# A change to a kernel

A Trainium2 kernel in Tile. Each change is traced through the code before it is run; then its result is given, and at the end why.

## The inputs

From the reference program:

~~~python
D_MODEL = 1024
BATCH = 1
SEQ = 512
DEPTH = 2
N_A = DEPTH // 2
N_B = DEPTH - N_A
HEAD_DIM = 64
MEM_LEN = 256
N_MEM_HEADS = 4
MEM_WIDTH = N_MEM_HEADS * HEAD_DIM
MIX_WIDTH = D_MODEL - MEM_WIDTH
CONV_CH = MIX_WIDTH
CONV_WIDTH = 31
N_FOX_HEADS = MIX_WIDTH // HEAD_DIM
D_FF = 2816
FFN_CONV_WIDTH = 3
BLOCK_Q = 128
RMS_EPS = 1e-6
LN_EPS = 1e-5
GRID_W = 64
CHUNK = 128
Q_BLOCK = 128
D_A = D_MODEL // 2
H_A = 8
HD_A = D_A // H_A
D_B = D_MODEL // 2
H_B = D_B // HEAD_DIM
KV_HEADS = 2
Q_PER_KV = H_B // KV_HEADS
D_KV = KV_HEADS * HEAD_DIM
ROPE_AXIS_DIM = HEAD_DIM // 2
ROPE_THETA = 10000.0
EPS = 1e-6
SPLITS = (D_A, D_A, D_A, D_B, D_KV, D_KV, D_B)
D_IN = sum(SPLITS)
D_MIX = D_A + D_B
_drawn_inputs = setup_inputs
def setup_inputs(seed=0):
    out = dict(first_inputs(seed))
    for name, value in second_inputs(seed + 1).items():
        if name != "x":
            out[name + "_2"] = value
    return out
def setup_inputs(seed=0):
    import zlib
    import numpy as np
    out = dict(_drawn_inputs(seed))
    spreads = {}
    factors = {'ln_b': 2.724, 'g_mem': 6.029, 'ln_a_b_2': 3.948, 'q_norm_g_2': 8.0, 'k_norm_g_2': 8.0}
    for name, (base, spread) in spreads.items():
        noise = np.random.default_rng([zlib.crc32(name.encode()), seed]).standard_normal(out[name].shape)
        drawn = base * np.exp(spread * noise) if base else spread * noise
        out[name] = __import__('jax').numpy.asarray(drawn.astype(out[name].dtype))
    for name, factor in factors.items():
        out[name] = (out[name] * factor).astype(out[name].dtype)
    return out
~~~

## The kernel

This version passes the check below. Parts that the changes do not touch are left out, as marked.

~~~python
from collections import deque
from contextlib import ExitStack
import concourse.bass as bass
import concourse.tile as tile
from concourse import mybir
from concourse._compat import with_exitstack
F32 = mybir.dt.float32
F32R = mybir.dt.float32r
I32 = mybir.dt.int32
AF = mybir.ActivationFunctionType
ALU = mybir.AluOpType
AX = mybir.AxisListType
ENG = mybir.EngineType
S = 512
D = 1024
KD = 8
MEM = 256
DFF = 2816
NP = DFF // 128
CH = 768
TAPS = 31
PE_TAPS = 12
RMS_EPS = 1e-6
LN_EPS = 1e-5
GROUPS = [list(range(0, 6)), list(range(6, 12)), list(range(12, 17)), list(range(17, 22))]
def ffn_steps():
    steps, todo = [], []
    for g, pairs in enumerate(GROUPS):
        for n, i in enumerate(pairs):
            steps.append(("pair", i))
            if n >= 1:
                steps += todo[:3]
                todo = todo[3:]
        steps += todo
        todo = [("down", g, m) for m in range(8)]
    return steps + todo
def weight_plan():
    plan = []
    def add(*names, cols=1024):
        plan.extend((n, cols) for n in names)
    for i in range(6):
        add(f"ga.{i}", f"gg.{i}")
    for l in range(2):
        add(f"mk{l}.0", f"mk{l}.1")
    add(*[f"mv.{c}" for c in range(4)])
    add("qm0.0", "qm0.1")
    for l in range(2):
        if l == 1:
            add("qm1.0", "qm1.1")
            add(*[f"q.{t}" for t in range(6)])
            add("f")
            add(*[f"va.{c}" for c in range(4)])
            add(*[f"vb.{c}" for c in range(2)])
            add(*[f"k.{t}" for t in range(6)])
        add(*[f"o{l}.{m}" for m in range(8)])
        for st in ffn_steps():
            if st[0] == "pair":
                add(f"ug{l}.{st[1]}", f"uv{l}.{st[1]}")
            else:
                add(f"dn{l}.{st[1]}.{st[2]}", cols=128 * len(GROUPS[st[1]]))
    for l in range(2):
        add(f"bk{l}")
        add(*[f"bq{l}.{t}" for t in range(4)])
        add(*[f"bw{l}.{c}" for c in range(4)])
        add(f"bv{l}", f"bh{l}.0", f"bh{l}.1", f"bh{l}.2", f"ws{l}", f"bh{l}.3")
        add(*[f"bu{l}.{t}" for t in range(4)])
        add(*[f"bg{l}.{t}" for t in range(4)])
        add(*[f"bo{l}.{m}" for m in range(8)])
    offs, at = {}, 0
    for name, cols in plan:
        offs[name] = (at, cols)
        at += 128 * cols
    return plan, offs, at
PLAN, OFFS, WTOTAL = weight_plan()
ORDER = [n for n, _ in PLAN]
PCOLS = [
    ("g_mix", 16), ("b_glu", 12), ("w_dw_a", 6 * TAPS), ("b_dw_a", 6), ("ln_g", 6), ("ln_b", 6),
    ("g_kv", 8), ("b_f", 1), ("g_mem", 8), ("g_ffn", 16), ("w_dw_f", 2 * 44 * 3), ("b_dw_f", 88),
    ("g_final", 8), ("pre_g", 16), ("post_g", 16), ("qn", 2), ("kn", 2), ("onehot", 12), ("sel", 2),
    ("lng2", 8), ("lnb2", 8),
]
POFF, _at = {}, 0
for _n, _w in PCOLS:
    POFF[_n] = (_at, _w)
    _at += _w
PTOTAL = _at
OPB = 40
@with_exitstack
def two_blocks_kernel(ctx: ExitStack, tc: tile.TileContext, xT, memT, wflat, params, ident_d, mask_d,
                      rope, sbrow, pgrow, out):
    nc = tc.nc
    V, A, G, T = nc.vector, nc.scalar, nc.gpsimd, nc.tensor
    gp = ctx.enter_context(tc.tile_pool(name="gp", bufs=1))
    pp = ctx.enter_context(tc.tile_pool(name="pp", bufs=1, space=bass.MemoryType.PSUM))
    def op(dt=F32R, n="op"):
        return gp.tile([128, 512], dt, tag="op", name=n, bufs=OPB)
    def ps(tag, bufs):
        return pp.tile([128, 512], F32, tag=tag, name=tag, bufs=bufs)
    def ps_mm():
        return ps("mm", 4)
    def ps_s():
        return ps("s", 2)
    def ps_t():
        return ps("t", 2)
    def small(shape, n, bufs=4):
        return gp.tile(shape, F32, tag=n, name=n, bufs=bufs)
    prm = gp.tile([128, PTOTAL], F32, name="prm")
    ident = gp.tile([128, 128], F32, name="ident")
    identr = gp.tile([128, 128], F32R, name="identr")
    maskr = gp.tile([128, 128], F32R, name="maskr")
    mraw = op(F32, "mraw")[:, :128]
    ones = gp.tile([128, 128], F32, name="ones")
    onesr = gp.tile([128, 128], F32R, name="onesr")
    gfp = gp.tile([128, 8], F32, name="gfp")
    qg8 = gp.tile([128, 2], F32, name="qg8")
    x = [gp.tile([128, S], F32, name=f"x{k}") for k in range(KD)]
    def P(name, i=0, w=1):
        o = POFF[name][0] + i
        return prm[:, o:o + w]
    def tt(o, a, b, f):
        V.tensor_tensor(out=o, in0=a, in1=b, op=f)
    def stt(o, a, s, b, f0, f1):
        V.scalar_tensor_tensor(out=o, in0=a, scalar=s, in1=b, op0=f0, op1=f1)
    def ts(o, a, s1, f0, s2=None, f1=None):
        if f1 is None:
            V.tensor_scalar(out=o, in0=a, scalar1=s1, scalar2=None, op0=f0)
        else:
            V.tensor_scalar(out=o, in0=a, scalar1=s1, scalar2=s2, op0=f0, op1=f1)
    def act(o, a, f, **k):
        A.activation(out=o, in_=a, func=f, **k)
    def f32(ap):
        return ap.bitcast(F32)
    def mm(o, l, r, start, stop):
        T.matmul(out=o, lhsT=l, rhs=r, start=start, stop=stop)
    def mm3(o, lh, ll, rh, rl, start, stop):
        mm(o, lh, rh, start, False)
        mm(o, lh, rl, False, False)
        mm(o, ll, rh, False, stop)
    clock = [0]
    delayed = []
    back = deque()
    def later(n, fn):
        delayed.append((clock[0] + n, fn))
    def tick():
        clock[0] += 1
        while delayed and min(d[0] for d in delayed) <= clock[0]:
            i = min(range(len(delayed)), key=lambda j: delayed[j][0])
            delayed.pop(i)[1]()
        if back:
            back.popleft()()
    def flush():
        while delayed:
            i = min(range(len(delayed)), key=lambda j: delayed[j][0])
            delayed.pop(i)[1]()
    def drain():
        while back or delayed:
            tick()
    def run(gen, n=None):
        for _ in gen:
            tick()
            if n is not None:
                n -= 1
                if n == 0:
                    return False
        return True
    def chain(gens):
        for g in gens:
            yield from g
    def split(src, hi, lo, n=0):
        A.copy(hi, src)
        if n:
            later(n, lambda: tt(lo, src, f32(hi), ALU.subtract))
        else:
            tt(lo, src, f32(hi), ALU.subtract)
    def split_scaled(src, s, hi, lo, n=0):
        act(hi, src, AF.Copy, scale=s)
        if n:
            later(n, lambda: stt(lo, src, s, f32(hi), ALU.mult, ALU.subtract))
        else:
            stt(lo, src, s, f32(hi), ALU.mult, ALU.subtract)
    wat = {"dma": 0, "split": 0}
    raws, parts = {}, {}
    def wdma_to(i):
        while wat["dma"] <= min(i, len(ORDER) - 1):
            n = wat["dma"]
            off, c = OFFS[ORDER[n]]
            raws[n] = gp.tile([128, 1024], F32, tag="wraw", name="wraw", bufs=2)
            nc.sync.dma_start(out=raws[n][:, :c], in_=wflat[off:off + 128 * c].rearrange("(p c) -> p c", p=128))
            wat["dma"] += 1
    def wsplit_to(i):
        while wat["split"] <= min(i, len(ORDER) - 1):
            n = wat["split"]
            wdma_to(n)
            c = OFFS[ORDER[n]][1]
            raw = raws.pop(n)
            hi = gp.tile([128, 1024], F32R, tag="whi", name="whi", bufs=3)
            lo = gp.tile([128, 1024], F32R, tag="wlo", name="wlo", bufs=3)
            split(raw[:, :c], hi[:, :c], lo[:, :c])
            parts[n] = hi, lo
            wat["split"] += 1
            wdma_to(n + 2)
    def weights(name):
        i = ORDER.index(name)
        wsplit_to(i)
        return i, parts.pop(i)
    def mt(name, ops, evac, ks=None):
        i, (hi, lo) = weights(name)
        o = ps_mm()
        n = len(ops)
        w = ops[0][0].shape[-1]
        for e, k in enumerate(ks or range(n)):
            c = slice(k * 128, (k + 1) * 128)
            mm3(o[:, :w], hi[:, c], lo[:, c], ops[k][0], ops[k][1], e == 0, e == n - 1)
            if e == 1:
                wsplit_to(i + 2)
            yield
        evac(o)
    def mts(names, ops, evacs):
        ws = []
        for n in names:
            i, w = weights(n)
            ws.append(w)
        os = [ps_mm() for _ in names]
        for k in range(KD):
            c = slice(k * 128, (k + 1) * 128)
            for (hi, lo), o in zip(ws, os):
                mm3(o, hi[:, c], lo[:, c], ops[k][0], ops[k][1], k == 0, k == KD - 1)
            yield
        wsplit_to(i + 2)
        for e, o in zip(evacs, os):
            e(o)
    def token_major(names, ops, width, per, evac):
        nb = ops[0][0].shape[-1] // 128
        os = [ps_mm() for _ in range(nb)]
        for c, n in enumerate(names):
            i, (hi, lo) = weights(n)
            for kk in range(per):
                k = c * per + kk
                w = slice(kk * width, (kk + 1) * width)
                for t in range(nb):
                    b = slice(t * 128, (t + 1) * 128)
                    mm3(os[t][:, :width], ops[k][0][:, b], ops[k][1][:, b], hi[:, w], lo[:, w],
                        k == 0, k == KD - 1)
                    if kk == 0 and t == 1:
                        wsplit_to(i + 2)
                    yield
        for t in range(nb):
            evac(t, os[t])
    def colsum(srcs, rhs, w=1):
        nb = srcs[0].shape[-1] // 128
        o = ps_t()
        ov = o[:, :nb * len(srcs) * w].rearrange("p (b s w) -> p b s w", b=nb, w=w)
        for s, src in enumerate(srcs):
            for b in range(nb):
                mm(ov[:, b, s, :], src[:, b * 128:(b + 1) * 128], rhs, True, True)
        return ov
    def rsqrt(o, v):
        n = v.shape[-1]
        i = gp.tile([128, 40], I32, tag="rsi", name="rsi", bufs=1)[:, :n]
        t = gp.tile([128, 40], F32, tag="rst", name="rst", bufs=1)[:, :n]
        ts(i, v.bitcast(I32), 1, ALU.logical_shift_right)
        ts(o.bitcast(I32), i, -1.0, ALU.mult, float(0x5F3759DF), ALU.add)
        for _ in range(3):
            tt(t, o, o, ALU.mult)
            stt(t, t, -0.5, v, ALU.mult, ALU.mult)
            stt(o, t, 1.5, o, ALU.add, ALU.mult)
    def spread_a(r, w=128):
        nb = r.shape[1]
        R = gp.tile([128, 4, 128], F32, tag="spread", name="spread", bufs=1)
        V.tensor_copy(R[:, :nb, :].rearrange("p b (g w) -> p b g w", w=w),
                      r.unsqueeze(3).to_broadcast([128, nb, 128 // w, w]))
        return R, nb
    def spread_b(Rn, dst):
        R, nb = Rn
        o = ps_t()
        for b in range(nb):
            T.transpose(out=o[:, b * 128:(b + 1) * 128], in_=R[:, b, :], identity=ident)
        A.copy(dst, o[:, :nb * 128])
    def rb_tile():
        return gp.tile([128, S], F32, tag="rb", name="rb", bufs=1)
    class Sq:
        def __init__(self, n=S, tag="ss"):
            self.ss = gp.tile([128, n], F32, tag=tag, name=tag, bufs=1)
            self.n = n
            self.first = True
        def add(self, src, n=0, **k):
            if self.first:
                act(self.ss, src, AF.Square, **k)
                self.first = False
                return
            q = gp.tile([128, S], F32, tag="sq", name="sq", bufs=2)[:, :self.n]
            act(q, src, AF.Square, **k)
            if n:
                later(n, lambda: tt(self.ss, self.ss, q, ALU.add))
            else:
                tt(self.ss, self.ss, q, ALU.add)
    class Norm:
        def __init__(self, sq, d=D, eps=RMS_EPS):
            self.sq, self.d, self.eps = sq, d, eps
        def a(self):
            c = colsum([self.sq.ss], ones[:, 0:1])[:, :, 0, 0]
            n = c.shape[-1]
            v = small([128, 4], "var")
            self.r = small([128, 4], "rs4")
            ts(v[:, :n], c, 1.0 / self.d, ALU.mult, self.eps, ALU.add)
            rsqrt(self.r[:, :n], v[:, :n])
            self.R = spread_a(self.r[:, :n].unsqueeze(2))
        def b(self, dst=None):
            self.rb = rb_tile() if dst is None else dst
            spread_b(self.R, self.rb)
    def feed(k, gname, gi, sq=None, h=None, n=0):
        h = h or (op(), op())
        split_scaled(x[k], P(gname, gi + k), h[0], h[1], n)
        if sq is not None:
            sq.add(x[k], n)
        return h
    def residual(hs, sq, gname, gi):
        def done(m, o):
            tt(x[m], x[m], o, ALU.add)
            hs.append(feed(m, gname, gi, sq, None, 1))
        return done
    HALVES = ((slice(0, 64), slice(64, 128)), (slice(64, 128), slice(0, 64)))
    def stack_hi(src, tiles, dup):
        for hh, (r, o) in enumerate(HALVES):
            t = tiles[2 * hh] if dup else tiles[hh]
            A.copy(t[r], src[r])
            if dup:
                A.copy(t[o], src[r])
    def stack_lo(src, tiles, dup):
        for hh, (r, o) in enumerate(HALVES):
            if dup:
                h, l = tiles[2 * hh], tiles[2 * hh + 1]
                tt(l[r], src[r], f32(h[r]), ALU.subtract)
                A.copy(l[o], f32(l[r]))
            else:
                t = tiles[hh]
                tt(t[o], src[r], f32(t[r]), ALU.subtract)
    class Pair:
        def __init__(self, wp, prep, nks, value, mask, sink):
            self.wp, self.prep, self.nks, self.value, self.mask, self.sink = wp, prep, nks, value, mask, sink
            self.nj = nks[-1] // 128
            self.scale = None
    class Head:
        def __init__(self, pair, hh):
            self.pair, self.hh = pair, hh
        def begin(self):
            p = self.pair
            if self.hh == 0:
                p.sums = small([128, 8], "sums", 3)
            self.p = [None] * 4
        def scores(self, i):
            p = self.pair
            nk = p.nks[i]
            self.s = ps_s()
            q = slice(i * 128, (i + 1) * 128)
            terms = p.terms[self.hh]
            for a, (st, mv) in enumerate(terms):
                mm(self.s[:, :nk], st[:, q], mv[:, :nk], a == 0, a == len(terms) - 1 and not p.mask)
            if p.mask:
                mm(self.s[:, nk - 128:nk], identr, maskr, False, True)
        def maxima(self, i):
            nk = self.pair.nks[i]
            self.nm = small([128, 1], "nmx")
            V.reduce_max(out=self.nm, in_=self.s[:, :nk], axis=AX.X, negate=True)
            if self.pair.scale:
                tt(self.nm, self.nm, self.pair.scale(self.hh, i), ALU.mult)
        def exps(self, i):
            p = self.pair
            nk = p.nks[i]
            self.p[i] = p.wp.tile([128, nk], F32, tag=f"p{i}", name=f"p{i}", bufs=2)
            c = 4 * self.hh + i
            scale = p.scale(self.hh, i) if p.scale else 1.0
            act(self.p[i], self.s[:, :nk], AF.Exp, bias=self.nm, scale=scale, accum_out=p.sums[:, c:c + 1])
        def order(self, i):
            return i
        def first(self, j):
            return next(i for i, nk in enumerate(self.pair.nks) if nk > j * 128)
        def turn(self, j):
            i0 = self.first(j)
            self.t = ps_t()
            for i in range(i0, 4):
                T.transpose(out=self.t[:, (i - i0) * 128:(i - i0 + 1) * 128],
                            in_=self.p[i][:, j * 128:(j + 1) * 128], identity=ident)
        def turn_hi(self, j):
            w = (4 - self.first(j)) * 128
            self.th = self.pair.wp.tile([128, w], F32R, tag=f"th{j}", name=f"th{j}", bufs=1)
            A.copy(self.th, self.t[:, :w])
        def turn_lo(self, j):
            w = (4 - self.first(j)) * 128
            self.tl = self.pair.wp.tile([128, w], F32R, tag=f"tl{j}", name=f"tl{j}", bufs=1)
            tt(self.tl, self.t[:, :w], f32(self.th), ALU.subtract)
            self.turned = self.th, self.tl
        def product(self, j):
            if j == 0:
                self.o = ps_mm()
            vh, vl = self.pair.value(j)
            mm3(self.o[:, self.first(j) * 128:], vh, vl, self.turned[0], self.turned[1],
                j == 0, j == self.pair.nj - 1)
        def finish(self):
            p = self.pair
            r = HALVES[self.hh][0]
            if self.hh == 0:
                p.on = p.wp.tile([128, S], F32, tag="on", name="on", bufs=1)
            tt(p.on[r], self.o[r], p.rb[r], ALU.mult)
            if self.hh == 1:
                p.sink(p.on)
        def sums_a(self):
            p = self.pair
            ri = small([128, 8], "rinv", 2)
            V.reciprocal(out=ri, in_=p.sums)
            p.R = spread_a(ri.rearrange("p (h b) -> p b h", h=2), 64)
        def sums_b(self):
            p = self.pair
            p.rb = p.wp.tile([128, S], F32, tag="arb", name="arb", bufs=1)
            spread_b(p.R, p.rb)
    LAG = 0
    def attention(pairs, fill):
        heads = [Head(p, hh) for p in pairs for hh in range(2)]
        def at(g):
            return (heads[g // 4], g % 4) if 0 <= g < 4 * len(heads) else (None, 0)
        for g in range(4 * len(heads) + LAG + 5):
            a, i = at(g)
            b, j = at(g - 4 - LAG)
            c, k = at(g - 5 - LAG)
            if a:
                if i == 0:
                    a.begin()
                a.scores(a.order(i))
            t = b and j < b.pair.nj
            if t:
                b.turn(b.order(j))
            if c and k < c.pair.nj:
                c.product(c.order(k))
            if a:
                a.maxima(a.order(i))
            if t:
                b.turn_hi(b.order(j))
            if a:
                a.exps(a.order(i))
            if t:
                b.turn_lo(b.order(j))
            if b and b.hh == 1:
                if j == 0:
                    b.sums_a()
                if j == 1:
                    b.sums_b()
                if j == 2:
                    heads[(g - 4 - LAG) // 4 - 1].finish()
            fill(g // 4, g % 4)
            if c and c.hh == 1 and k == 3:
                c.finish()
    def mem_attention(wp, qs, ks, vs, outs, qd_tile):
        pairs = []
        for t in range(2):
            def value(j, t=t):
                c = slice(j * 256 + t * 128, j * 256 + (t + 1) * 128)
                return vs[0][:, c], vs[1][:, c]
            def sink(on, t=t):
                outs[t] = (op(), op())
                split(on, outs[t][0], outs[t][1], 1)
            p = Pair(wp, None, [256] * 4, value, False, sink)
            def prep(p=p, t=t):
                qd = [qd_tile() for _ in range(4)]
                stack_hi(qs[t], qd, True)
                stack_lo(qs[t], qd, True)
                p.terms = [[(qd[2 * hh + a], ks[t][:, hh * 256:(hh + 1) * 256]) for a in range(2)]
                           for hh in range(2)]
            p.prep = prep
            pairs.append(p)
        return pairs
    ln0 = ExitStack()
    wp = ln0.enter_context(tc.tile_pool(name="l0", bufs=1, reuse_waits="tile"))
# ... lines 473 to 498 left out
    mrb = wp.tile([128, MEM], F32, name="mrb")
    dwh = wp.tile([128, 6 * TAPS], F32R, name="dwh")
    dwl = wp.tile([128, 6 * TAPS], F32, name="dwl")
    def mem_feed(c):
        hi, lo = op(), op()
        for a in range(2):
            cs = slice(a * MEM, (a + 1) * MEM)
            m_sq.add(mem_raw[c][:, cs])
            split_scaled(mem_raw[c][:, cs], P("g_mem", 2 * c + a), hi[:, cs], lo[:, cs])
            mem_ops.append((hi[:, cs], lo[:, cs]))
    vc = []
    vs = op(F32, "vs")
    behind = deque()
    def background(n):
        for _ in range(min(n, len(behind))):
            behind.popleft()()
    def conv_products(i, vh, vl):
        o = ps_mm()
        for t in range(PE_TAPS):
            dh = wp.tile([128, 128], F32R, tag="dh", name="dh", bufs=8)
            dl = wp.tile([128, 128], F32R, tag="dl", name="dl", bufs=8)
            c = i * TAPS + t
            G.tensor_scalar(out=dh, in0=ident, scalar1=f32(dwh[:, c:c + 1]), scalar2=1.0, op0=ALU.mult, op1=ALU.mult)
            G.tensor_scalar(out=dl, in0=ident, scalar1=dwl[:, c:c + 1], scalar2=1.0, op0=ALU.mult, op1=ALU.mult)
            mm3(o, dh, dl, vh[:, t:t + S], vl[:, t:t + S], t == 0, t == PE_TAPS - 1)
        return o
    def conv_taps(i, v):
        y = op(F32, "vc")
        vc.append(y)
        def tap(t):
            w = P("w_dw_a", i * TAPS + t)
            if t == PE_TAPS:
                ts(y, v[:, t:t + S], w, ALU.mult, P("b_dw_a", i), ALU.add)
            else:
                stt(y, v[:, t:t + S], w, y, ALU.mult, ALU.add)
        for t in range(PE_TAPS, TAPS):
            behind.append(lambda t=t: tap(t))
    def conv_join(i, o):
        tt(vc[i], vc[i], o, ALU.add)
        if i:
            tt(vs, vs if i > 1 else vc[0], vc[i], ALU.add)
    prev = None
    for i in range(7):
        if i < 6:
# ... lines 543 to 556 left out
            v = wp.tile([128, S + 30], F32, tag="v", name="v", bufs=2)
# ... lines 558 to 561 left out
            g = wp.tile([128, S], F32, tag="gg", name="gg", bufs=2)
# ... lines 563 to 566 left out
            vh = wp.tile([128, S + 30], F32R, tag="vh", name="vh", bufs=2)
            vl = wp.tile([128, S + 30], F32R, tag="vl", name="vl", bufs=2)
# ... lines 569 to 581 left out
    def mem_key(l):
        def evac(o):
            kf = wp.tile([128, MEM], F32, tag="mkf", name="mkf", bufs=2)
            tt(kf, o[:, :MEM], mrb, ALU.mult)
            kt = op()
            memk[l].append(kt)
            t = [kt[:, :MEM], kt[:, MEM:]]
            stack_hi(kf, t, False)
            later(1, lambda: stack_lo(kf, t, False))
        return evac
    def mem_value(t, o):
        for l in range(2):
            cs = slice(t * 256, (t + 1) * 256)
            split_scaled(o[:, l * 256:(l + 1) * 256], m_norm.r[:, t:t + 1], memv[l][0][:, cs], memv[l][1][:, cs])
    def queries(to, alloc, nm):
        def evac(o):
            q = alloc()
            stt(q, o, 0.125, nm.rb, ALU.mult, ALU.mult)
            to.append(q)
        return evac
# ... lines 602 to 612 left out
    for t in range(2):
        run(mt(f"qm0.{t}", h, queries(qs, lambda: wp.tile([128, S], F32, tag="qm", name="qm", bufs=2), norm)))
    mix = []
    def layer_norm():
# ... lines 617 to 619 left out
        R = spread_a(mu.unsqueeze(2))
# ... lines 621 to 638 left out
    memo = [None, None]
    pairs = mem_attention(wp, qs, memk[0], memv[0], memo, lambda: op(n="qd"))
    pairs[0].prep()
    lnorm = layer_norm()
    def fill(n, s):
        if n == 0 and s == 1:
            pairs[1].prep()
        next(lnorm, None)
        tick()
    attention(pairs, fill)
    run(lnorm)
    flush()
# ... lines 651 to 658 left out
    ln0.close()
    def ffn(l, h, sq, done):
        with tc.tile_pool(name=f"ffn{l}", bufs=1, reuse_waits="tile") as wp:
            norm = Norm(sq)
            ops = {}
            ys = {}
            def half(i, hf, o):
                wn = ("ug", "uv")[hf]
                w = POFF["w_dw_f"][0] + (l * 44 + hf * NP + i) * 3
                u = wp.tile([128, S], F32, tag=wn, name=wn, bufs=2)
                y = wp.tile([128, S], F32, tag="y" + wn, name="y" + wn, bufs=2)
                tt(u, o, norm.rb, ALU.mult)
                act(y, u, AF.Copy, scale=prm[:, w + 2:w + 3])
                ys[i, hf] = y
                def taps():
                    stt(y[:, 1:], u[:, :S - 1], prm[:, w + 1:w + 2], y[:, 1:], ALU.mult, ALU.add)
                    stt(y[:, 2:], u[:, :S - 2], prm[:, w:w + 1], y[:, 2:], ALU.mult, ALU.add)
                    if hf == 0:
                        act(y, y, AF.Silu, bias=P("b_dw_f", l * 44 + i))
                        return
                    stt(y, y, P("b_dw_f", l * 44 + NP + i), ys[i, 0], ALU.add, ALU.mult)
                    ops[i] = (op(), op())
                    split(y, ops[i][0], ops[i][1], 1)
                later(2, taps)
            for step in ffn_steps():
                if step[0] == "down":
                    g, m = step[1:]
                    last = g == len(GROUPS) - 1
                    if last and m == 0:
                        flush()
                    run(mt(f"dn{l}.{g}.{m}", [ops[i] for i in GROUPS[g]],
                           lambda o: done(m, o) if last else tt(x[m], x[m], o, ALU.add)))
                    continue
                i = step[1]
                gate = mt(f"ug{l}.{i}", h, lambda o: half(i, 0, o))
                val = mt(f"uv{l}.{i}", h, lambda o: half(i, 1, o))
                if i == 0:
                    hold = []
                    run(mt(f"ug{l}.{i}", h, hold.append))
                    flush()
                    norm.a()
                    run(val, 4)
                    norm.b()
                    half(i, 0, hold[0])
                else:
                    run(gate)
                run(val)
    hs, sq = [], Sq()
    done = residual(hs, sq, "g_ffn", 0)
    for m in range(8):
        run(mt(f"o0.{m}", memo + mix, lambda o: done(m, o)))
    h, sq1 = [], Sq()
    ffn(0, hs, sq, residual(h, sq1, "g_mix", 8))
    with tc.tile_pool(name="l1", bufs=1, reuse_waits="tile") as wp:
        norm = Norm(sq1)
        qs, hold = [], []
        to_q = queries(qs, lambda: wp.tile([128, S], F32, tag="qm", name="qm", bufs=2), norm)
        run(mt("qm1.0", h, hold.append))
        flush()
        norm.a()
        gen = mt("qm1.1", h, to_q)
        run(gen, 5)
        norm.b()
        to_q(hold[0])
        run(gen)
        Q = []
        to_Q = queries(Q, lambda: op(F32, "qf"), norm)
        def last_query():
            for k, _ in enumerate(mt("q.5", h, to_Q)):
                feed(k, "g_kv", 0, None, h[k], 1)
                yield
        qgen = chain([mt(f"q.{t}", h, to_Q) for t in range(5)] + [last_query()])
        def qd_tile():
            return wp.tile([128, S], F32R, tag="qd", name="qd", bufs=6)
        memo = [None, None]
        pairs = mem_attention(wp, qs, memk[1], memv[1], memo, qd_tile)
        pairs[0].prep()
        def fill(n, s):
            if n == 1 and s == 1:
                pairs[1].prep()
            run(qgen, 2)
        attention(pairs, fill)
        run(qgen)
        flush()
        y = wp.tile([128, S], F32, tag="th0", name="fy", bufs=1)
        e = wp.tile([128, S], F32, tag="tl0", name="fe", bufs=1)
        u = wp.tile([128, S], F32, tag="th1", name="fu", bufs=1)
        cum = wp.tile([128, S], F32, tag="tl1", name="fc", bufs=1)
        ch = wp.tile([128, S], F32R, tag="p3", name="ch", bufs=2)
        mv = wp.tile([128, S], F32R, name="mv")
        st = wp.tile([128, S], F32, name="st")
        g = [slice(32 * i, 32 * (i + 1)) for i in range(4)]
        def gates(o):
            tt(y, o, norm.rb, ALU.mult)
            ts(y, y, P("b_f"), ALU.add)
            stt(e, y, -1.0, y, ALU.mult, ALU.min)
            act(e, e, AF.Exp)
        def logs():
            ts(u, e, 1.0, ALU.add)
            stt(e, u, -1.0, e, ALU.add, ALU.subtract)
            act(u, u, AF.Ln)
        def sums():
            tt(u, u, e, ALU.subtract)
            stt(y, y, 0.0, u, ALU.min, ALU.subtract)
            V.memset(e, 1.0)
            V.tensor_tensor_scan(out=cum, data0=e, data1=y, initial=0.0, op0=ALU.mult, op1=ALU.add)
            A.copy(ch, cum)
        def rows():
            act(mv[g[0]], f32(ch[g[0]]), AF.Copy, scale=-1.0)
            tt(mv[g[1]], f32(ch[g[1]]), cum[g[1]], ALU.subtract)
            A.copy(mv[g[2]], e[g[2]])
            A.copy(mv[g[3]], e[g[3]])
            V.memset(st[0:64], 1.0)
            A.copy(st[g[2]], f32(ch[g[2]]))
            tt(st[g[3]], cum[g[3]], f32(ch[g[3]]), ALU.subtract)
        run(mt("f", h, gates))
        later(4, logs)
        later(8, sums)
        later(12, rows)
        VA = [None] * 4
        VB = [None] * 2
        def value_a(t, o):
            VA[t] = (op(), op())
            split_scaled(o, norm.r[:, t:t + 1], VA[t][0], VA[t][1], 1)
        def value_b(t, o):
            if t % 2 == 0:
                VB[t // 2] = (op(), op())
            cs = slice((t % 2) * 256, (t % 2) * 256 + 256)
            split_scaled(o[:, :256], norm.r[:, t:t + 1], VB[t // 2][0][:, cs], VB[t // 2][1][:, cs], 1)
        run(token_major([f"va.{c}" for c in range(4)], h, 512, 2, value_a))
        run(token_major([f"vb.{c}" for c in range(2)], h, 256, 4, value_b))
        K = []
        def key(o):
            kf = wp.tile([128, S], F32, tag="qm", name="kf", bufs=2)
            tt(kf, o, norm.rb, ALU.mult)
            K.append(kf)
        run(mt("k.0", h, key))
        run(mt("k.1", h, key))
        kgen = chain([mt(f"k.{t}", h, key) for t in range(2, 6)])
        mix = [None] * 6
        def fox(p):
            def value(j):
                if p < 4:
                    cs = slice(p * 128, (p + 1) * 128)
                    return VA[j][0][:, cs], VA[j][1][:, cs]
                c = (j % 2) * 256 + (p - 4) * 128
                return VB[j // 2][0][:, c:c + 128], VB[j // 2][1][:, c:c + 128]
            def sink(on):
                mix[p] = (op(), op())
                split(on, mix[p][0], mix[p][1], 1)
            pair = Pair(wp, None, [128, 256, 384, 512], value, True, sink)
            def prep():
                ks = [wp.tile([128, S], F32R, tag="ks", name="ks", bufs=4) for _ in range(2)]
                stack_hi(K[p], ks, False)
                yield
                stack_lo(K[p], ks, False)
                yield
                yield
                yield
                qd = [qd_tile() for _ in range(4)]
                stack_hi(Q[p], qd, True)
                yield
                stack_lo(Q[p], qd, True)
                yield
                pair.terms = []
                for hh in range(2):
                    sh = wp.tile([128, S], F32R, tag="sh", name="sh", bufs=3)
                    G.tensor_scalar(out=sh, in0=st, scalar1=P("onehot", 2 * p + hh), scalar2=1.0,
                                    op0=ALU.mult, op1=ALU.mult)
                    pair.terms.append([(qd[2 * hh], ks[hh]), (qd[2 * hh + 1], ks[hh]), (sh, mv)])
            pair.prep = prep
            return pair
        pairs = [fox(p) for p in range(6)]
        for _ in pairs[0].prep():
            pass
        preps = chain([p.prep() for p in pairs[1:]])
        nexts = {}
        def fill(n, s):
            p = n // 2 + 1
            if n % 2 == 0 and s == 0 and p < 6:
                nexts[p] = pairs[p].prep()
            if run(kgen, 1):
                tick()
            if p in nexts:
                next(nexts[p], None)
        with tc.manual_schedule():
            attention(pairs, fill)
        flush()
    hs, sq = [], Sq()
    done = residual(hs, sq, "g_ffn", 8)
    for m in range(8):
        run(mt(f"o1.{m}", memo + mix, lambda o: done(m, o)))
    tt(gfp, P("g_final", 0, 8), P("pre_g", 0, 8), ALU.mult)
    ts(qg8, P("qn", 0, 2), 0.125, ALU.mult)
    h, sq1, sq2 = [], Sq(), Sq(tag="ss2")
    def final(m, o):
        tt(x[m], x[m], o, ALU.add)
        hl = (op(), op())
        split_scaled(x[m], gfp[:, m:m + 1], hl[0], hl[1], 1)
        sq1.add(x[m], 1)
        sq2.add(x[m], 2, scale=P("g_final", m))
        h.append(hl)
    ffn(1, hs, sq, final)
    class NormTwo:
        def a(self):
            c = colsum([sq1.ss, sq2.ss], ones[:, 0:1])[:, :, :, 0]
            v = small([128, 4], "var")
            rf = small([128, 4], "rs4")
            ts(v, c[:, :, 0], 1.0 / D, ALU.mult, RMS_EPS, ALU.add)
            rsqrt(rf, v)
            v = small([128, 4], "var")
            r = small([128, 4], "rs4")
            ts(v, c[:, :, 1], 1.0 / D, ALU.mult)
            tt(v, v, rf, ALU.mult)
            tt(v, v, rf, ALU.mult)
            ts(v, v, RMS_EPS, ALU.add)
            rsqrt(r, v)
            tt(r, r, rf, ALU.mult)
            self.r, self.rf = r, rf
            self.R = spread_a(r.unsqueeze(2))
        def b(self):
            self.rb = rb_tile()
            spread_b(self.R, self.rb)
            self.R = spread_a(self.rf.unsqueeze(2))
        def c(self):
            self.rbf = wp.tile([128, S], F32, name="rbf")
            spread_b(self.R, self.rbf)
    for l in range(2):
        with tc.tile_pool(name=f"b{l}", bufs=1, reuse_waits="tile") as wp:
            def work(tag, bufs=1, dt=F32):
                return wp.tile([128, S], dt, tag=tag, name=tag, bufs=bufs)
            cos, sin = work("cos"), work("sin")
            sbt = wp.tile([128, 4, 128], F32, name="sbt")
            nc.sync.dma_start(out=cos, in_=rope[:, :S])
            nc.sync.dma_start(out=sin, in_=rope[:, S:])
            nc.sync.dma_start(out=sbt, in_=sbrow[l].rearrange("p (t i) -> p t i", t=4))
            norm = NormTwo() if l == 0 else Norm(sq1)
            sqs, Qs, kd = [], [], []
            kraw = []
            def turned(qg, dst, dup):
                d = {}
                def s0():
                    d["sw"] = work("sw", 2)
                    V.stream_shuffle(out=d["sw"], in_=qg, mask=[(j + 16) % 32 for j in range(32)])
                def s1():
                    tt(qg, qg, cos, ALU.mult)
                    tt(d["sw"], d["sw"], sin, ALU.mult)
                def s2():
                    tt(qg, qg, d["sw"], ALU.add)
                    d["t"] = [op() for _ in range(4 if dup else 2)]
                    dst.append(d["t"])
                    stack_hi(qg, d["t"], dup)
                def s3():
                    stack_lo(qg, d["t"], dup)
                return [s0, s1, s2, s3]
            def squares(o):
                q = op(F32, "rsq")
                act(q, o, AF.Square)
                sqs.append(q)
            def key(o):
                raw = op(F32, "raw")
                act(raw, o, AF.Copy, scale=P("kn", l))
                squares(o)
                kraw.append(raw)
            def query(o):
                raw = op(F32, "raw")
                act(raw, o, AF.Copy, scale=qg8[:, l:l + 1])
                squares(o)
                back.extend(turned(raw, Qs, False))
            if l == 0:
                run(mt("bk0", h, key))
                flush()
                norm.a()
                for t in range(4):
                    run(mt(f"bq0.{t}", h, query))
                    if t == 0:
                        norm.b()
                    if t == 1:
                        norm.c()
            else:
                gen = mts([f"bk{l}", f"bq{l}.0", f"bq{l}.1"], h, [key, query, query])
                for k in range(KD + 1):
                    if k < KD:
                        update(k)
                    if k:
                        update_lo(k - 1)
                        next(gen)
                next(gen, None)
                norm.a()
                run(mt(f"bq{l}.2", h, query))
                norm.b()
                run(mt(f"bq{l}.3", h, query))
            fac = small([128, 4, 10], "fac", 1)
            fr = small([128, 4, 10], "fr", 1)
            def head_norms():
                c = colsum(sqs, P("sel", 0, 2), 2)
                r2 = small([128, 4], "r2", 1)
                tt(r2, norm.r, norm.r, ALU.mult)
                ts(fac, c.rearrange("p b s w -> p b (s w)"), 1.0 / 64, ALU.mult)
                tt(fac, fac, r2.unsqueeze(2).to_broadcast([128, 4, 10]), ALU.mult)
                ts(fac, fac, RMS_EPS, ALU.add)
                rsqrt(fr.rearrange("p b s -> p (b s)"), fac.rearrange("p b s -> p (b s)"))
                tt(fac, fr, norm.r.unsqueeze(2).to_broadcast([128, 4, 10]), ALU.mult)
            def key_scale():
                R = spread_a(fac[:, :, 0:2], 64)
                f = work("sw", 2)
                def s1():
                    spread_b(R, f)
                def s2():
                    tt(kraw[0], kraw[0], f, ALU.mult)
                return [s1, s2] + turned(kraw[0], kd, True)
            vn = [None] * 4
            va = []
            mv4 = small([128, 4, 2], "mv4", 1)
            rv4 = small([128, 4], "rv4", 1)
            rs4 = small([128, 4], "rn4", 1)
            def gate_value(t, o):
                v = wp.tile([128, S], F32, tag=f"p{t}", name="va", bufs=2)
                va.append(v)
                act(v, o, AF.Copy, scale=norm.r[:, t:t + 1])
                def stats():
                    bs = small([128, 6], "bs")
                    V.bn_stats(out=bs, in_=v)
                    V.bn_aggr(out=mv4[:, t, :], in_=bs)
                back.append(stats)
            def gate_scale():
                ts(rv4, mv4[:, :, 1], RMS_EPS, ALU.add)
                rsqrt(rs4, rv4)
            def gate_norm(t):
                ts(va[t], va[t], mv4[:, t, 0:1], ALU.subtract, rs4[:, t:t + 1], ALU.mult)
                vn[t] = (work(f"th{t}", 1, F32R), work(f"tl{t}", 1, F32R))
                split(va[t], vn[t][0], vn[t][1])
            gen = token_major([f"bw{l}.{c}" for c in range(4)], h, 512, 2, gate_value)
            run(gen, 3)
            head_norms()
            back.extend(key_scale())
            run(gen)
            back.append(gate_scale)
            back.extend([lambda t=t: gate_norm(t) for t in range(4)])
            vv = []
            def attn_value(o):
                vt = work("vt")
                tt(vt, o, norm.rb, ALU.mult)
                def turn():
                    o = ps_t()
                    for b in range(4):
                        T.transpose(out=o[:, b * 128:(b + 1) * 128], in_=vt[:, b * 128:(b + 1) * 128], identity=ident)
                    vv.extend((op(), op()))
                    split(o, vv[0], vv[1])
                later(2, turn)
            run(mt(f"bv{l}", h, attn_value))
            gb = []
            def gate_b(o):
                g = op(F32, "gate")
                tt(g, o, norm.rb, ALU.mult)
                act(g, g, AF.Silu)
                gb.append(g)
            z = []
            def spatial():
                i, (wh, wl) = weights(f"ws{l}")
                for hf in range(2):
                    o = ps_mm()
                    cs = slice(hf * 512, (hf + 1) * 512)
                    mm(o, onesr, wh[:, cs], True, False)
                    mm(o, onesr, wl[:, cs], False, True)
                    ov = o.rearrange("p (t e i) -> p t e i", t=2, e=2)
                    for t in range(2):
                        for e, r in enumerate(HALVES[0]):
                            b = sbt[r, 2 * hf + t, :]
                            stt(b, ov[r, t, e, :], P("lnb2", 4 * l + 2 * hf + t)[r], b, ALU.mult, ALU.add)
                    yield
                for t in range(4):
# ... lines 1031 to 1055 left out
            def gate_u(t):
                def evac(o):
                    u = work("u")
                    tt(u, o, norm.rb, ALU.mult)
                    tt(z[t], z[t], u, ALU.mult)
                return evac
            def gate_a(t):
                def evac(o):
                    g = work(f"g{t}") if t > 1 else work(("cos", "sin")[t])
                    tt(g, o, norm.rb, ALU.mult)
                    ga.append(g)
                return evac
            def finish_a(t):
                act(ga[t], ga[t], AF.Silu)
                tt(z[t], z[t], ga[t], ALU.mult)
                ya[t] = (op(), op())
                split(z[t], ya[t][0], ya[t][1], 1)
            pairs = []
            for t in range(4):
                def value(j):
                    cs = slice(j * 128, (j + 1) * 128)
                    return vv[0][:, cs], vv[1][:, cs]
                def sink(on, t=t):
                    tt(on, on, gb[t], ALU.mult)
                    yb[t] = (op(), op())
                    split(on, yb[t][0], yb[t][1], 1)
                p = Pair(wp, None, [512] * 4, value, False, sink)
                p.terms = [[(Qs[t][hh], kd[0][2 * hh + a]) for a in range(2)] for hh in range(2)]
                p.scale = lambda hh, i, t=t: fac[:, i, 2 * t + 2 + hh:2 * t + 3 + hh]
                pairs.append(p)
            jobs = chain([mt(f"bu{l}.{t}", h, gate_u(t)) for t in range(4)]
                         + [mt(f"bg{l}.{t}", h, gate_a(t)) for t in range(4)])
            if l == 0:
                for k in range(KD):
                    back.append(lambda k=k: stt(x[k], x[k], P("g_final", k), norm.rbf, ALU.mult, ALU.mult))
            def fill(n, s):
                if run(jobs, 2):
                    tick()
                if n == 8:
                    if s == 0:
                        run(jobs)
                    finish_a(s)
            attention(pairs, fill)
            drain()
            kin = [4, 5, 6, 0, 1, 2, 3, 7]
# ... lines 1101 to 1104 left out
                def out_tile(m):
                    def evac(o):
                        g = op(F32, "og")
                        sq.add(o, 1)
                        act(g, o, AF.Copy, scale=P("post_g", m))
                        og.append(g)
                    return evac
# ... lines 1112 to 1117 left out
                def update(k):
                    tt(og[k], og[k], post.rb, ALU.mult)
                    tt(x[k], x[k], og[k], ALU.add)
                    h.append((op(), op()))
                    act(h[k][0], x[k], AF.Copy, scale=P("pre_g", 8 + k))
                def update_lo(k):
                    stt(h[k][1], x[k], P("pre_g", 8 + k), f32(h[k][0]), ALU.mult, ALU.subtract)
                    sq1.add(x[k])
                continue
            pg = wp.tile([128, D], F32, name="pg")
# ... lines 1128 to 1138 left out
            def out_half(hf, t, o):
                c = 2 * t + hf
                j = gp.tile([128, S], F32, tag="sq", name="sq", bufs=2)
                act(j, o, AF.Square, accum_out=osq[:, c:c + 1])
                og[t][hf] = op(F32, "og")
                tt(og[t][hf], o, pg[:, hf * 512:(hf + 1) * 512], ALU.mult)
            def out_rows(t):
                v, r = small([128, 1], "ov"), small([128, 1], "or")
                tt(v, osq[:, 2 * t:2 * t + 1], osq[:, 2 * t + 1:2 * t + 2], ALU.add)
                ts(v, v, 1.0 / D, ALU.mult, RMS_EPS, ALU.add)
                rsqrt(r, v)
                for hf in range(2):
                    g = og[t][hf]
                    stt(g, g, r, xt[2 * t + hf], ALU.mult, ALU.add)
                    nc.sync.dma_start(out=out[t * 128:(t + 1) * 128, hf * 512:(hf + 1) * 512], in_=g)
# ... lines 1154 to 1156 left out
            for c in range(4):
                i = ORDER.index(f"bo1.{4 + c}")
                if i in parts:
                    hi, lo = parts.pop(i)
                    ws += [(hi[:, k * 512:(k + 1) * 512], lo[:, k * 512:(k + 1) * 512]) for k in range(2)]
                    continue
                wdma_to(i)
                raw = raws.pop(i)
                wdma_to(i + 2)
                for kk in range(2):
# ... lines 1167 to 1176 left out
def _layout(inputs):
    import numpy as np
    a = {k: np.asarray(v) for k, v in inputs.items()}
    def ktile(w):
        k, m = w.shape
        return w.reshape(k // 128, 128, m).transpose(1, 0, 2).reshape(128, -1)
# ... lines 1183 to 1210 left out
    for l in range(2):
# ... lines 1212 to 1216 left out
        for i in range(NP):
            c[f"ug{l}.{i}"] = ktile(wu[:, i * 128:(i + 1) * 128])
            c[f"uv{l}.{i}"] = ktile(wu[:, DFF + i * 128:DFF + (i + 1) * 128])
        for g, pairs in enumerate(GROUPS):
            rows = wd[pairs[0] * 128:(pairs[-1] + 1) * 128]
            for m in range(8):
                c[f"dn{l}.{g}.{m}"] = ktile(rows[:, m * 128:(m + 1) * 128])
# ... lines 1224 to 1247 left out
    def cols(v):
        return v.reshape(-1, 128).T
# ... lines 1250 to 1283 left out
def kernel(**inputs):
# ... lines 1285 to 1291 left out
    for name, v in _layout(inputs).items():
        v = _np.ascontiguousarray(v)
        arrays[f"in_{name}_dram"] = v
        args.append(nc.dram_tensor(f"in_{name}_dram", v.shape, _mybir.dt.from_np(v.dtype), kind="ExternalInput").ap())
    args.append(nc.dram_tensor("out_0_dram", (S, D), _mybir.dt.float32, kind="ExternalOutput").ap())
    with _tile.TileContext(nc) as tc:
        two_blocks_kernel(tc, *args)
    r = _run(nc, [arrays], core_ids=[0])
    return _np.ascontiguousarray(r.results[0]["out_0_dram"])[None]
~~~

## The check

Each version is built for the chip and then run in the instruction-level simulator with its race detector on. The run must end, and the outputs must be finite and agree with the reference within bounds. A version can fail by a data race, a semaphore race, a deadlock, NaN or inf, wrong values, a read of memory that it has not written, or a refusal by the build. The simulator fills memory that was never written with NaN and refuses most reads of bytes that still belong to an earlier tile. Tile gives a tile its slot at its first write; tiles of one tag take their slots in the order in which the code first writes them, while other ready work may be reordered; a deadlock over slots is found when the kernel is built. The race detector takes semaphore waits and drains, with what follows from them, as order. Queue order serves between TensorE's matmuls and transposes, except in the row-tile case below; on another engine it does not order a compute instruction's write after an earlier compute instruction's read, whatever the distance. It also counts as data races, when nothing orders them, two engines on one PSUM bank and 32-partition quadrant, reads included; two matmuls from different row tiles of one tiling mode into one bank and quadrant; and two Pool instructions in which different Q7 cores both read or both write the same 16 partitions, the cores being counted from each operand's start partition. A wait on an engine's compute instruction covers its earlier compute instructions. Most reads of SBUF or PSUM bytes last written under another tensor's name are refused, padding included.

## Change 1, to the kernel above

~~~diff
--- before.py
+++ after.py
@@ -84,7 +84,7 @@
     POFF[_n] = (_at, _w)
     _at += _w
 PTOTAL = _at
-OPB = 40
+OPB = 34
 @with_exitstack
 def two_blocks_kernel(ctx: ExitStack, tc: tile.TileContext, xT, memT, wflat, params, ident_d, mask_d,
                       rope, sbrow, pgrow, out):
@@ -184,7 +184,7 @@
         while wat["dma"] <= min(i, len(ORDER) - 1):
             n = wat["dma"]
             off, c = OFFS[ORDER[n]]
-            raws[n] = gp.tile([128, 1024], F32, tag="wraw", name="wraw", bufs=2)
+            raws[n] = gp.tile([128, 1024], F32, tag="wraw", name="wraw", bufs=3)
             nc.sync.dma_start(out=raws[n][:, :c], in_=wflat[off:off + 128 * c].rearrange("(p c) -> p c", p=128))
             wat["dma"] += 1
     def wsplit_to(i):
@@ -193,7 +193,7 @@
             wdma_to(n)
             c = OFFS[ORDER[n]][1]
             raw = raws.pop(n)
-            hi = gp.tile([128, 1024], F32R, tag="whi", name="whi", bufs=3)
+            hi = gp.tile([128, 1024], F32R, tag="whi", name="whi", bufs=4)
             lo = gp.tile([128, 1024], F32R, tag="wlo", name="wlo", bufs=3)
             split(raw[:, :c], hi[:, :c], lo[:, :c])
             parts[n] = hi, lo
@@ -841,8 +841,7 @@
                 tick()
             if p in nexts:
                 next(nexts[p], None)
-        with tc.manual_schedule():
-            attention(pairs, fill)
+        attention(pairs, fill)
         flush()
     hs, sq = [], Sq()
     done = residual(hs, sq, "g_ffn", 8)
~~~

### Trace

1. The hunks in order.
 - `OPB = 34`: tag "op" in `gp`, tiles [128,512] of 4 bytes, falls from 40 slots to 34.
 - "wraw" goes from 2 slots to 3 ([128,1024] F32).
 - "whi" goes from 3 slots to 4, while "wlo" stays at 3.
 - `tc.manual_schedule()` around the fox `attention(pairs, fill)` is removed, so those instructions go to the ordinary scheduler.

2. Space. An op tile takes 2 KiB per partition, so six fewer give back 12 KiB. One wraw and one whi cost 4 KiB each. The net is 4 KiB less, so no SBUF overflow comes from these hunks.

3. Weight ring. Does an extra wraw or whi slot break a pairing? `wsplit_to` pops `raws`, writes hi and lo, then calls `wdma_to(n + 2)`. Tiles are still written in `ORDER`, and more slots only relax waits. Lo keeps its 3 slots, as before, so the split runs no further ahead than lo allows. The line `parts[n] = hi, lo` keeps the two together.

4. Removed schedule block. Could the reordered fox attention race? Every access there goes through pool tiles, and Tile derives its semaphores from tile accesses; `ps("s", 2)`, `ps("t", 2)` and `ps("mm", 4)` give each tile its own bank, 8 banks in all. No hand-written wait belonged to the block. What remains of it is slot order, which depends on the next counts.

5. Op tiles in the first FFN. Is 34 already short there? `hs` holds 8 pairs, 16 tiles. Group 0 makes `ops[0..5]`, 12 tiles, held until `dn0.0.7`. `memk[1]` holds two `kt` tiles. The allocation of `memv` is left out, so its count is not guessed. Without it the sum is 30 before group 1. `ffn_steps` gives pair 6, pair 7, three downs, pair 8, three downs, pair 9, two downs. In written order ops 6 to 9 add 8 tiles before group 0 is released: 38 without memv. The downs of group 0 do not read ops 7 to 9, however, and u and y have two slots each, so ready downs may be pulled forward and release the 12. This place is a possible stall, not a certain one.

6. Op tiles in block "l1", after memory attention. Live tiles by their later readers:
 - `h`: 16, rewritten in place by `feed(k, "g_kv", 0, None, h[k], 1)`, and read by va, vb and every `k.{t}`.
 - `Q`: 6, from `to_Q` with `op(F32, "qf")`, read only in fox `prep`.
 - `memo`: 2 pairs, 4, read by `o1.{m}` with `memo + mix`.
 
 That makes 26. `value_a` runs for t = 0 to 3 and writes `VA[t] = (op(), op())`: 8 more, 34. Every slot is now taken.

7. `value_b` then writes `VB[0]` at t = 0 and `VB[1]` at t = 2: 4 more, 38 in all. With 40 slots this fits; with 34 the first VB tile waits for a release. VA is read by `product` in fox attention, so what could be freed early?

8. Candidates for release.
 - `h` needs `k.0` to `k.5`. `token_major` for vb holds `os = [ps_mm() for _ in range(nb)]`, nb = 4, all four "mm" banks, until `value_b` evacuates each. So K waits for VB.
 - `memo` waits for `o1`, which needs every `mix`, hence VB.
 - `Q[0]` can be read early: `stack_hi` and `stack_lo` need only `qd`, which has 6 slots once memory attention is done. It takes 4 and frees one op tile.
 - `Q[1]` needs 4 more qd tiles and finds 2; the first four are held for `scores`, which reads `ks`, hence K.
 
 At most one slot opens, then, which serves `VB[0]` hi.

9. Could that single slot unwind the chain? `split_scaled` writes hi, then lo. Lo finds no slot. The scaled subtraction is the last reader of `os[0]`, so bank 0 of "mm" stays held. The `VB[1]` tiles, third and fourth in tag order, wait behind lo and keep the banks of t = 2 and 3. Bank 1 (t = 1) has its own lo write into the same `VB[0]` lo tile, which has no slot either. No mm bank becomes free, `k.0` never starts, and the cycle VB → op slot → Q, h → K → mm bank → VB is closed.

10. Weighing. The cycle in step 9 holds on every reordering that keeps the first-write order of a tag. The FFN place in step 5 would end the same way if met earlier. Space, weight ring and schedule removal show no fault of their own. The forecast is a slot deadlock, found while the kernel is built.

Verdict before the run: it deadlocks (chance of passing: 4 in 100).

### Result

The version deadlocked.

~~~text
DeadlockException: Deadlock detected!
Tile qd_6070 (needed by I-6101, InstTensorTensor from kernel.py::121) is waiting for a slot of tag 'qd' (without tag= or offset=, a tile's tag is its name) of pool 'l1' (bufs=6); all of that tag's slots are held by qd_5970, qd_5971, qd_5972, qd_5973, qd_6069, qd_6071.
Tile sh_6129 (needed by I-6130, InstTensorScalarPtr from kernel.py::826) is waiting for a slot of tag 'sh' (without tag= or offset=, a tile's tag is its name) of pool 'l1' (bufs=3); all of that tag's slots are held by sh_5982, sh_5984, sh_6127.
Tile op_5890 (needed by I-5892, InstActivation from kernel.py::130) is waiting for a slot of tag 'op' (without tag= or offset=, a tile's tag is its name) of pool 'gp' (bufs=34); all of that tag's slots are held by op_4774, op_4775, op_4802, op_4803, op_4832, op_4833, op_4862, op_4863, op_4892, op_4893, op_4922, op_4923, op_4952, op_4953, op_4982, op_4983, op_5391, op_5392, op_5541, op_5542, op_5758, op_5759, op_5761, op_5762, op_5764, op_5765, op_5767, op_5768, op_5886, qf_5280, qf_5375, qf_5463, qf_5521, qf_5575.
Tile mm_5894 (needed by I-5895, InstMatmult from kernel.py::134) is waiting for a slot of tag 'mm' (without tag= or offset=, a tile's tag is its name) of pool 'pp' (bufs=4); all of that tag's slots are held by mm_5770, mm_5771, mm_5772, mm_5773.
Tile whi_6016 (needed by I-6018, InstTensorCopy from kernel.py::170) is waiting for a slot of tag 'whi' (without tag= or offset=, a tile's tag is its name) of pool 'gp' (bufs=4); all of that tag's slots are held by whi_5784, whi_5838, whi_5905, whi_5938.
Tile wlo_5939 (needed by I-5941, InstTensorTensor from kernel.py::121) is waiting for a slot of tag 'wlo' (without tag= or offset=, a tile's tag is its name) of pool 'gp' (bufs=3); all of that tag's slots are held by wlo_5785, wlo_5839, wlo_5906.
[cut]
~~~

## Trying a fix

Steps 6 to 9 found this: op_5890 is the lo tile of `VB[0]`, op_5886 its hi, and mm_5770 to mm_5773 the four held banks. `OPB = 34` set it off. The repair supplies VB's four tiles from idle "ss", "ss2" and "sq" slots, plus two op slots for `mix`.

~~~diff
--- before.py
+++ after.py
@@ -85,5 +85,5 @@
     _at += _w
 PTOTAL = _at
-OPB = 34
+OPB = 36
 @with_exitstack
 def two_blocks_kernel(ctx: ExitStack, tc: tile.TileContext, xT, memT, wflat, params, ident_d, mask_d,
@@ -783,5 +783,6 @@
         def value_b(t, o):
             if t % 2 == 0:
-                VB[t // 2] = (op(), op())
+                tags, nb = ((("sq", "sq"), 2) if t else (("ss", "ss2"), 1))
+                VB[t // 2] = [gp.tile([128, S], F32R, tag=tag, name="vb", bufs=nb) for tag in tags]
             cs = slice((t % 2) * 256, (t % 2) * 256 + 256)
             split_scaled(o[:, :256], norm.r[:, t:t + 1], VB[t // 2][0][:, cs], VB[t // 2][1][:, cs], 1)
~~~

VB takes slots unused from `norm.a()` until fox attention ends. `h`, `memo` and VA then hold 28 op tiles; at `mix[1]`, three Q tiles and two mix pairs bring 35. Two op slots cost 4 KiB, so the total equals the passing kernel's. The first FFN got through with 34. The risk is a later peak between 36 and 40, likely in the left-out lines of the last blocks, which the first deadlock would have hidden. Chance of passing: 66 in 100.

The patched version passed the check.

The run confirms that the patched version builds, ends and agrees with the reference; it was not run on a chip. The patch cures the slot cycle for the check and keeps wider rings and free scheduling. It gives up two of the six op slots saved. VB's move is not proven necessary. "op_5890 is the lo tile of `VB[0]`" is false: an `InstActivation` writes a hi, here that of `VB[1]`.

## Why change 1 failed

`OPB = 34` is too few between block "l1"'s projections and fox attention. What the trace and the try have wrong is the tile next in line. The four `value_b` calls run without a tick, and `split_scaled` puts each lo write off by `later`. The order of first writes is therefore `VB[0]` hi, `VB[1]` hi, `VB[0]` lo, `VB[1]` lo.

The one slot that `Q[0]` frees goes to `VB[0]` hi. `VB[1]` hi then waits, with both lo tiles behind it. The deferred subtractions still have to read the banks, so `k.0` cannot start. Without K, pair 0's `scores` cannot release the qd tiles that `Q[1]` needs.

The deciding rule is the build's: slots are given at first write, in written order per tag. Before the change, 40 slots held the 38 tiles wanted here, whatever `Q[0]` did.

On a chip. The build stops while the instructions are being ordered, so no program exists and nothing reaches a chip.

The trace in hindsight. The forecast was right, and steps 6 to 8 count the tiles correctly. Step 9 reaches the real cycle but is false in its order: "The `VB[1]` tiles, third and fourth in tag order, wait behind lo". `VB[1]` hi is second, `VB[0]` lo third and `VB[1]` lo fourth, because the lo writes are deferred until after all four evacuations.

Step 5's FFN doubt, which leaves the unprinted `memv` uncounted, is settled for 36 slots, as the patched version passes. At 34 the message shows the stop in "l1". The later peak that the try's forecast feared did not stop the build at 36 either.

To carry over. When a change lowers the slot count of a shared tag, count its live tiles at each hand-over between stages, in order of first write with deferred writes placed where they run, and ask whether any release needs a tile still waiting.
